# A change to a kernel

A Trainium2 kernel in raw Bass. Each change is traced through the code before it is run; then its result is given, and at the end why.

## The inputs

From the reference program:

~~~python
D_MODEL = 1024
BATCH = 1
SEQ = 512
DEPTH = 2
GRID_W = 64
CTX_LEN = 256
N_MOD = 9
D_FF = 2816
RMS_EPS = 1e-6
A_HEADS = 8
A_KV_HEADS = 2
A_HEAD_DIM = 64
WINDOW = 128
BLOCK = WINDOW
ROPE_BASE = 10000.0
B_HEADS = 4
B_DK = 64
B_DV = 128
B_GATE_RANK = 16
B_GATE_NORM = 16.0
B_CHUNK = 64
POOL_WINDOWS = (2, 4, 8, 16)
POOL_GROUP = D_MODEL // len(POOL_WINDOWS)
A_Q = A_HEADS * A_HEAD_DIM
A_KV = A_KV_HEADS * A_HEAD_DIM
B_QK = B_HEADS * B_DK
B_V = B_HEADS * B_DV
PROJ_SIZES = (A_Q, A_KV, A_KV, B_QK, B_QK, B_V, B_V, 2 * B_GATE_RANK)
PROJ_DIM = A_Q + 2 * A_KV + 2 * B_QK + 2 * B_V + 2 * B_GATE_RANK
MIX_OUT = A_Q + B_V
DEPTH_2 = 1
M_HEADS = 4
M_V_DIM = 128
M_QK_DIM = 64
M_CHUNK = 64
WINDOWS = (128, 512, 2048)
DILATIONS = (1, 4, 16)
ROT_DIM = A_HEAD_DIM // 4
ROPE_THETA = 500000.0
MIX_WIDTH = M_HEADS * M_V_DIM + A_HEADS * A_HEAD_DIM
IN_COLS = sum(IN_SPLITS)
HALF_STEP = 0.5
EPS = 1e-6
NEG_INF = -1e30
_drawn_inputs = setup_inputs
def setup_inputs(seed=0):
    out = dict(first_inputs(seed))
    for name, value in second_inputs(seed + 1).items():
        if name != "x":
            out[name + "_2"] = value
    return out
def setup_inputs(seed=0):
    import zlib
    import numpy as np
    out = dict(_drawn_inputs(seed))
    spreads = {}
    factors = {'b_mod': 3.782,
     'w_a2_f': 4.567,
     'b_a_f': 8.0,
     'w_a2_b': 3.524,
     'b_a_b': 8.0,
     'sink': 8.0,
     'gla_g': 7.691,
     'b_ada_2': 2.859,
     'g_ffn1_2': 8.0,
     'g_mix_2': 8.0,
     'g_q_2': 8.0,
     'g_k_2': 8.0,
     'g_mh_2': 64.0,
     'g_ffn2_2': 23.354,
     'g_final_2': 8.437}
    for name, (base, spread) in spreads.items():
        noise = np.random.default_rng([zlib.crc32(name.encode()), seed]).standard_normal(out[name].shape)
        drawn = base * np.exp(spread * noise) if base else spread * noise
        out[name] = jnp.asarray(drawn.astype(out[name].dtype))
    for name, factor in factors.items():
        out[name] = (out[name] * factor).astype(out[name].dtype)
    return out
~~~

## The kernel

This version passes the check below. Parts that the changes do not touch are left out, as marked.

~~~python
from collections import namedtuple
from contextlib import ExitStack
import numpy as np
import concourse.bass as bass
from concourse import mybir
F32 = mybir.dt.float32
F32R = mybir.dt.float32r
BF16 = mybir.dt.bfloat16
I32 = mybir.dt.int32
ALU = mybir.AluOpType
ACT = mybir.ActivationFunctionType
AXX = mybir.AxisListType.X
D = 1024
T = 512
TC = 256
W = T + TC
FF = 2816
NF = FF // 128
# ... lines 19 to 33 left out
MQ, MK, MV, MO, MG, DQ, DK, DV = 0, 2, 4, 8, 12, 13, 17, 21
NIN2 = 25
Tok = namedtuple("Tok", "sem value")
NONE = Tok(None, 0)
class Sig:
    def __init__(self, sem):
        self.sem, self.n = sem, 0
    def next(self, by=1):
        self.n += by
        return Tok(self.sem, self.n)
class Eng:
    def __init__(self, e):
        self.e, self.passed = e, {}
    def wait_ge(self, sem, value):
        if value > self.passed.get(id(sem), 0):
            self.e.wait_ge(sem, value)
            self.passed[id(sem)] = value
class Step:
    def tensor(self, pe):
        pass
    def scalar(self, act):
        pass
    def vector(self, dve):
        pass
    def gpsimd(self, pool):
        pass
    def sync(self, sp):
        pass
class Load:
    def __init__(self, P, src):
        n = P.nload
        P.nload += 1
        self.src, self.slot = src, n % NRAW
        self.view = P.RAW[:, self.slot, :]
        self.landed = P.raw[self.slot].next(16)
        self.before, P.inslot[self.slot] = P.inslot[self.slot], self
        self.users = []
class LoadStep(Step):
    def __init__(self, ld):
        self.ld = ld
    def sync(self, sp):
        ld = self.ld
        if ld.before is not None:
# ... lines 77 to 82 stand in the diff
        ring.n += 1
        at = n % ring.size
        self.ld = ld
        self.hi, self.lo = ring.WH[:, at, :], ring.WL[:, at, :]
        self.before, ring.at[at] = ring.at.get(at), self
        self.hi_done, self.lo_done = P.s["w_hi"].next(), P.s["w_lo"].next()
        ld.users = [self.hi_done, self.lo_done]
        self.used = NONE
class Ring:
    def __init__(self, WH, WL, size):
        self.WH, self.WL, self.size, self.n, self.at = WH, WL, size, 0, {}
class Split(Step):
    def __init__(self, P, src, ring):
        self.load = LoadStep(Load(P, src))
        self.u = Unit(P, self.load.ld, ring)
    def sync(self, sp):
        self.load.sync(sp)
    def scalar(self, act):
        u = self.u
        act.wait_ge(*u.ld.landed)
        if u.before is not None:
            act.wait_ge(*u.before.used)
        act.e.activation(u.hi, u.ld.view, ACT.Copy).then_inc(u.hi_done.sem, 1)
    def vector(self, dve):
        u = self.u
        dve.wait_ge(*u.hi_done)
        dve.e.tensor_tensor(u.lo, u.ld.view, u.hi.bitcast(F32), ALU.subtract).then_inc(u.lo_done.sem, 1)
def dense(pe, out, u, ws, x, wide, first, last, done=NONE):
# ... lines 111 to 120 left out
class Consts(Step):
    def __init__(self, P):
        self.P = P
        for _ in range(3):
            self.landed = P.s["const"].next(16)
        P.consts = self.landed
        self.silu = [P.s["cond"].next() for _ in range(3)]
        P.cond = self.silu[-1]
    def sync(self, sp):
        P = self.P
        sp.e.dma_start(P.VT[:, :], P.a["vecs"]).then_inc(self.landed.sem, 16)
        sp.e.dma_start(P.K[:, :], P.a["consts"]).then_inc(self.landed.sem, 16)
        sp.e.dma_start(P.SEL6[:, :, :], P.a["sel6"]).then_inc(self.landed.sem, 16)
    def tensor(self, pe):
        pe.wait_ge(*self.landed)
    def vector(self, dve):
        dve.wait_ge(*self.landed)
    def gpsimd(self, pool):
        pool.wait_ge(*self.landed)
    def scalar(self, act):
        act.wait_ge(*self.landed)
        for i, n in enumerate(("c", "c_ctx", "c_2")):
            act.e.activation(self.P.SC[:, :, i], self.P.vec(n, 0, 8), ACT.Silu).then_inc(self.silu[i].sem, 1)
class LoadX(Step):
    def __init__(self, P):
# ... lines 146 to 242 stand in the diff
                dve.wait_ge(*self.sums[j])
            if jj == 1:
                t = dve.e.scalar_tensor_tensor(R[:, 0, :], M, 1.0, g, ALU.add, ALU.mult)
            elif jj == 2 and blk == 1 and third == 1:
                t = dve.e.tensor_tensor(R[:, 2, :], M, P.vec("pool_scale", 0, 8), ALU.mult)
            elif jj == 2:
                t = dve.e.tensor_scalar(R[:, 2, :], M, 1.0 if third == 1 else 0.5, None, ALU.mult)
            if jj:
                t.then_inc(self.ders[j].sem, 1)
class Sums:
    def __init__(self, P, w):
        self.P, self.w = P, w
        self.sq, self.add, self.free, self.ready = {}, {}, {}, {}
    def plan(self, k, ready):
        P = self.P
        self.free[k] = P.safree if k == 0 else P.sqfree[k % 2]
# ... lines 259 to 266 left out
    def square(self, act, k):
        P, w = self.P, self.w
        act.wait_ge(*self.ready[k])
        act.wait_ge(*self.free[k])
        dst = P.SA[:, 0:w] if k == 0 else P.SQ[:, k % 2, 0:w]
        act.e.activation(dst, P.XT[:, k, 0:w], ACT.Square).then_inc(self.sq[k].sem, 1)
        if k == 7:
            act.wait_ge(*self.before)
            act.e.activation(P.ROOT[:, 0:1], P.EPSC[0:6, :], ACT.Sqrt).then_inc(self.root.sem, 1)
    def late(self, dve, k):
# ... lines 277 to 282 left out
    def __init__(self, P, k, sums):
        self.k, self.sums = k, sums
        sums.plan(k, P.x_in)
    def scalar(self, act):
        self.sums.square(act, self.k)
    def vector(self, dve):
        self.sums.late(dve, self.k)
class Newton:
    def __init__(self, P, ss_ready):
        self.ready = ss_ready
        self.v, self.root = P.s["rs_dve"].next(), P.s["rs_act"].next()
        self.inv, self.half, self.prod, self.done = (P.s["rs_dve"].next() for _ in range(4))
    def scalar(self, act, R, V):
        act.wait_ge(*self.v)
        act.e.activation(R, V, ACT.Sqrt).then_inc(self.root.sem, 1)
    def vector(self, dve, R, V, ss, width):
# ... lines 299 to 303 left out
        dve.e.scalar_tensor_tensor(V, V, -0.5, R, ALU.mult, ALU.mult).then_inc(self.half.sem, 1)
        dve.wait_ge(*self.half)
# ... lines 306 to 308 left out
class Rstd(Step):
    def __init__(self, P, nq):
        self.P, self.nq = P, nq
        self.sat, self.read, self.free = P.sat, P.mod_read, P.downfree
        self.summed = P.safree = P.s["rs_sum"].next()
        self.newton = Newton(P, self.summed)
        P.rstd = self.done = P.s["rs_row"].next()
    def tensor(self, pe):
        P = self.P
        out = P.banks[7][0:6, 256:384]
        pe.wait_ge(*self.sat)
        pe.wait_ge(*self.read)
        for q in range(self.nq):
            m = pe.e.matmul(out, P.Z11[:, 5 - q:11 - q], P.SA[:, q * 128:(q + 1) * 128], start=q == 0, stop=True,
                            skip_group_check=q > 0)
        m.then_inc(self.summed.sem, 1)
# ... lines 325 to 330 left out
    def scalar(self, act):
        self.newton.scalar(act, self.P.R6[:, 0:128], self.P.R6[:, 128:256])
    def vector(self, dve):
        P = self.P
        self.newton.vector(dve, P.R6[:, 0:128], P.R6[:, 128:256], P.banks[7][0:6, 256:384], 1024)
class H:
    def __init__(self, HH, HL, HC):
        self.HH, self.HL, self.HC = HH, HL, HC
        self.hi, self.lo = {}, {}
# ... lines 340 to 344 left out
class NormSplit(Step):
    def __init__(self, P, mi, segs, h, after):
        self.P, self.mi, self.segs, self.h, self.after = P, mi, segs, h, after
        self.rstd = P.rstd
        self.order = [(n, k) for n in range(len(segs)) for k in range(8)]
        self.free, self.scaled = {}, {}
# ... lines 351 to 356 left out
        P.downfree = self.scaled[self.order[-1]]
# ... lines 358 to 362 left out
    def scalar(self, act):
        for t in self.after:
            act.wait_ge(*t)
        for n, k in self.order:
            c0, c1, j, t_, hh, hl = self.parts(n, k)
            act.wait_ge(*self.scaled[n, k])
            act.e.activation(hh, t_, ACT.Identity, bias=self.P.mod_b(self.mi, k, j)).then_inc(self.h.hi[k, c0].sem, 1)
    def vector(self, dve):
        P, h = self.P, self.h
# ... lines 372 to 378 left out
        dve.wait_ge(*self.rstd)
# ... lines 380 to 389 left out
class FinalNorm(Step):
    def __init__(self, P, gname, sums):
        self.P, self.gname, self.sums, self.rstd = P, gname, sums, P.rstd
        self.done = []
# ... lines 394 to 399 left out
        P.downfree = self.done[-1]
    def scalar(self, act):
        if self.sums:
            for k in range(8):
                self.sums.square(act, k)
    def vector(self, dve):
        P = self.P
        dve.wait_ge(*self.rstd)
# ... lines 408 to 413 left out
    def sync(self, sp):
        if not self.sums:
            for k in range(8):
                sp.wait_ge(*self.done[k])
                sp.e.dma_start(self.P.a["out"][:, k, :], self.P.XT[:, k, 0:T]).then_inc(self.P.stored.sem, 16)
            sp.wait_ge(*self.P.stored)
class Ffn:
    def __init__(self, P, ctx, mi, segs, h):
        self.P, self.mi, self.segs, self.h = P, mi, segs, h
# ... lines 423 to 425 left out
        sb = lambda n, s, dt: P.sb(ctx, P.name(n), s, dt)
# ... lines 427 to 440 left out
        P = self.P = F.P
        self.F, self.c, self.units = F, c, units
        ns = len(F.segs)
        self.bank, self.free, self.done = {}, {}, {}
# ... lines 445 to 454 left out
        self.copy, self.add, self.silu, self.mul, self.hi, self.lo, self.sfree, self.sxfree = ({} for _ in range(8))
# ... lines 456 to 478 left out
        F, P = self.F, self.P
# ... lines 480 to 507 left out
        F, P, c = self.F, self.P, self.c
# ... lines 509 to 528 left out
        F, P = self.F, self.P
# ... lines 530 to 547 left out
    def __init__(self, F, fs, units, sums=None):
        P = self.P = F.P
        self.F, self.fs, self.units, self.sums = F, fs, units, sums
        self.bank, self.free, self.done, self.evac = {}, {}, {}, {}
# ... lines 552 to 566 left out
        P.downfree = F.dfree[b]
    def tensor(self, pe):
        F, P, fs = self.F, self.P, self.fs
# ... lines 570 to 580 left out
    def scalar(self, act):
        if self.sums:
            for d in range(8):
                self.sums.square(act, d)
    def vector(self, dve):
        F, P = self.F, self.P
# ... lines 587 to 600 left out
        self.P, self.h, self.banks, self.side = P, h, banks, side
        self.free = {b: NONE for b in banks}
# ... lines 603 to 616 left out
        self.free = pr.free[self.b]
        self.out = pr.P.banks[self.b]
        self.done = None
# ... lines 620 to 638 left out
    def __init__(self, pr, p, dst, f, after=(), scale=1.0, bias=None, rows=None, XS=None):
        P = pr.P
        self.P, self.p, self.dst, self.f, self.after, self.scale, self.bias, self.rows = P, p, dst, f, after, scale, bias, rows
        self.ctx = p.c0 > 0
# ... lines 643 to 649 left out
        self.done = P.s["p_out"].next(self.n)
# ... lines 651 to 657 left out
        src = p.out
# ... lines 659 to 679 left out
        P = self.P = pr.P
        self.x, self.ready, self.PR, self.RT, self.TMP, self.tables = x, ready, PR, RT, TMP, tables
        self.b, self.free = pr.sidebank()
        self.turned = P.s["side_mm"].next()
        self.sin, self.cos = P.s["rope"].next(), P.s["rope"].next()
        self.before = P.ropedone
        P.ropedone = self.done = P.s["rope"].next()
        pr.sidefree[self.b] = self.sin
    def tensor(self, pe):
        pe.wait_ge(*self.ready)
        pe.wait_ge(*self.free)
        pe.wait_ge(*self.tables)
        pe.e.matmul(self.P.banks[self.b], self.PR, self.x, start=True, stop=True).then_inc(self.turned.sem, 1)
# ... lines 693 to 703 left out
        P = self.P = pr.P
        self.src, self.n, self.dst, self.ready = src, n, dst, ready
        self.b, self.free = pr.sidebank()
        self.turned = P.vbfree[slot] = P.s["side_mm"].next()
        self.done = pr.sidefree[self.b] = P.s["turn"].next()
        P.turned = self.done
# ... lines 710 to 715 left out
    def vector(self, dve):
        dve.wait_ge(*self.turned)
        dve.e.tensor_copy(self.dst, self.P.banks[self.b][:, 0:self.n * 128].rearrange("p (n f) -> p n f", f=128)).then_inc(self.done.sem, 1)
class Halves(Step):
    def __init__(self, pr, VB, VV, pair, ready):
        P = self.P = pr.P
        self.VB, self.VV, self.pair, self.ready = VB, VV, pair, ready
        self.bank, self.turned, self.done = [], [], []
# ... lines 724 to 729 left out
        P.vbfree[0] = P.vbfree[1] = self.turned[2]
        P.turned = self.done[2]
# ... lines 732 to 743 left out
    def vector(self, dve):
        for q in range(3):
            dve.wait_ge(*self.turned[q])
            dve.e.tensor_copy(self.VV[:, 4 * q:4 * q + 4, self.pair, :],
                              self.P.banks[self.bank[q][0]].rearrange("p (n f) -> p n f", f=128)).then_inc(self.done[q].sem, 1)
class PoolLoad(Step):
    def __init__(self, P, name, pairs, after=()):
        self.pairs, self.after = pairs, after
        for _ in pairs:
            self.landed = P.s[name].next(16)
# ... lines 754 to 756 left out
        for tile, src in self.pairs:
            pool.e.dma_start(tile, src).then_inc(self.landed.sem, 16)
class CopyTable(Step):
    def __init__(self, P, dst, src, landed):
        self.dst, self.src, self.landed = dst, src, landed
        self.done = P.s["table"].next()
    def scalar(self, act):
        act.wait_ge(*self.landed)
        act.e.activation(self.dst, self.src, ACT.Copy).then_inc(self.done.sem, 1)
class MixSplit(Step):
    def __init__(self, P, MIX, MH, ML, ready):
        self.MIX, self.MH, self.ML, self.ready = MIX, MH, ML, ready
        self.hi = [P.s["m_hi"].next() for _ in range(8)]
        self.lo = [P.s["m_lo"].next() for _ in range(8)]
# ... lines 771 to 782 left out
        self.P, self.mi, self.ms, self.d, self.u, self.sums = P, mi, ms, d, unit, sums
        self.b = d % 3
        self.free = bfree.get(self.b, NONE)
        self.done = unit.used = P.s["group"].next()
        self.evac = bfree[self.b] = P.s["out_add"].next()
        sums.plan(d, self.evac)
        P.downfree = NONE
# ... lines 790 to 799 left out
    def scalar(self, act):
        self.sums.square(act, self.d)
    def vector(self, dve):
        P = self.P
# ... lines 804 to 810 left out
        self.P, self.mi, self.H, self.TT, self.PAD, self.after = P, mi, H, TT, PAD, after
        self.rstd = P.rstd
# ... lines 813 to 815 left out
        P.downfree = self.mul[-1]
# ... lines 817 to 824 left out
        P = self.P
# ... lines 826 to 839 left out
        self.P, self.ph, self.g, self.tiles, self.landed = P, ph, g, tiles, landed
# ... lines 841 to 843 left out
        self.bank = [2 * (g % 2) + o for o in range(2)]
        self.free = [bfree.get(b, NONE) for b in self.bank]
        self.done = [P.s["group"].next() for _ in range(2)]
        plfree[g] = self.done[1]
    def tensor(self, pe):
        P, PL, WP = self.P, self.tiles["PL"], self.tiles["WP"]
# ... lines 850 to 860 left out
        PAD = ph.PAD
# ... lines 862 to 888 left out
        self.P, self.mi, self.grp, self.o, self.sums = P, mi, grp, o, sums
# ... lines 890 to 892 left out
    def scalar(self, act):
        self.sums.square(act, self.k)
    def vector(self, dve):
        P = self.P
# ... lines 897 to 903 left out
        self.P, self.QA, self.KA, self.VA, self.MIX = P, QA, KA, VA, MIX
        self.IDB, self.ML = CB[:, 0:128], CB[:, 128:384]
        sb = lambda n, s: P.sb(ctx, P.name(n), s, F32)
        self.PP, self.PT, self.ON = sb("P", [128, 2, 640]), sb("PT", [128, 3, 640]), sb("ON", [128, 2, 512])
        self.MX, self.NM, self.DEN, self.ES = (sb(n, [128, 2, 8]) for n in ("MX", "NM", "DEN", "ES"))
        self.SK, self.NSK, self.SD = sb("SK", [128, 8]), sb("NSK", [128, 8]), sb("SD", [8, 8])
        self.units = [(n, j, par) for n in range(4) for j in range(4) for par in range(2)]
        self.score, self.trans, self.pv, self.out = {}, {}, {}, {}
# ... lines 912 to 918 left out
        self.diag, self.spread = s.next(), w.P.s["win_mm"].next()
        self.copied, self.done = s.next(), s.next()
        w.sink = w.ofree = self.done
        w.ptpfree = []
    def tensor(self, pe):
        pe.wait_ge(*self.diag)
        P = self.w.P
        pe.e.matmul(P.banks[6][:, 0:8], P.ONE[0:8, :], self.w.SD[:, :], start=True, stop=True).then_inc(self.spread.sem, 1)
    def vector(self, dve):
        w, P = self.w, self.w.P
# ... lines 929 to 937 left out
        P = w.P
# ... lines 939 to 953 left out
        bl, nk, wide, view = self.view()
        rows = slice(64 * par, 64 * par + 64)
# ... lines 956 to 966 left out
        bl, nk, wide, view = self.view()
# ... lines 968 to 1165 left out
    def __init__(self, g, d, p):
        self.g, self.d, self.p, self.ready = g, d, p, g.gate[d, p]
        self.done = g.P.s["gla_dve"].next()
        g.scan[d, p] = self
# ... lines 1170 to 1192 left out
    def __init__(self, g, d):
        self.g, self.d, self.q = g, d, g.exps[d]
        self.done = self.q.tq = g.P.s["gla_dve"].next()
    def vector(self, dve):
        g = self.g
        dve.wait_ge(*self.q.exp)
        dve.e.scalar_tensor_tensor(g.QT[:, self.d, :, :], g.GQt[:, :, :], 0.125, g.E, ALU.mult, ALU.mult).then_inc(self.done.sem, 1)
class GlaK(Step):
    def __init__(self, g, d):
        self.g, self.d, self.q = g, d, g.exps[d]
        self.exp = self.q.kexp = g.P.s["gla_act"].next()
    def scalar(self, act):
        g = self.g
        act.wait_ge(*self.q.tq)
        act.e.activation(g.E, g.GN[self.d][:, :, 0:T], ACT.Exp, scale=0.0625).then_inc(self.exp.sem, 1)
class GlaKMul(Step):
    def __init__(self, g, d):
        self.g, self.d, self.q = g, d, g.exps[d]
        self.done = self.q.tk = g.P.s["gla_dve"].next()
    def vector(self, dve):
        g = self.g
        dve.wait_ge(*self.q.kexp)
        dve.e.tensor_tensor(g.KT[:, self.d, :, :], g.GKt[:, :, 0:T], g.E, ALU.mult).then_inc(self.done.sem, 1)
# ... lines 1216 to 1231 left out
    def __init__(self, g, d):
        self.g, self.ready = g, g.ended
        self.done = g.endexp = g.P.s["gla_act"].next()
    def scalar(self, act):
        act.wait_ge(*self.ready)
        act.e.activation(self.g.KE[:, :, :], self.g.KE[:, :, :], ACT.Exp, scale=0.0625).then_inc(self.done.sem, 1)
class GlaKE(Step):
    def __init__(self, g, d):
        self.g, self.ready = g, g.endexp
        self.done = g.kedone = g.P.s["gla_dve"].next()
    def vector(self, dve):
        g = self.g
        dve.wait_ge(*self.ready)
        dve.e.tensor_tensor(g.KE[:, :, :], g.KE[:, :, :], g.GKt[:, :, :], ALU.mult).then_inc(self.done.sem, 1)
# ... lines 1246 to 1344 left out
    def __init__(self, g, c):
        self.g, self.c = g, c
        self.done = g.P.s["gla_mm"].next()
        g.outs[c] = self
# ... lines 1349 to 1475 left out
    def __init__(self, SQ, RS, TM, RT, PR, landed, gained):
        self.SQ, self.RS, self.TM, self.RT, self.PR, self.landed, self.gained = SQ, RS, TM, RT, PR, landed, gained
        self.sqfree = self.rsfree = self.tmpfree = NONE
class QGain(Step):
    def __init__(self, P, GQ8, after):
        self.P, self.GQ8, self.after = P, GQ8, after
        self.done = P.s["rope"].next()
    def vector(self, dve):
        for t in self.after:
            dve.wait_ge(*t)
        dve.e.tensor_scalar(self.GQ8[:, :], self.P.vec("g_q_2"), 0.125, None, ALU.mult).then_inc(self.done.sem, 1)
# ... lines 1487 to 1517 left out
    def __init__(self, m):
        self.m = m
        self.t = [m.P.s["ml_act"].next() for _ in range(6)]
        m.gates = self.t[4:6]
# ... lines 1522 to 1570 left out
    def scalar(self, act):
        m, ab = self.m, self.m.EM[:, self.d, :]
        act.wait_ge(*self.sc.t[4])
        act.e.activation(ab, ab, ACT.Exp, scale=-1.0).then_inc(self.em.sem, 1)
# ... lines 1575 to 1652 left out
class MlSum(Step):
# ... lines 1654 to 1659 left out
    def tensor(self, pe):
# ... lines 1661 to 1670 left out
        pe.e.matmul(m.P.banks[3][0:36, full], m.OH[:, 35 - c:71 - c], a, start=n == 0, stop=True,
                    skip_group_check=n > 0).then_inc(self.done.sem, 1)
# ... lines 1673 to 1699 left out
    def scalar(self, act):
        m, d = self.m, self.d
        act.wait_ge(*self.last)
        act.e.activation(m.U[:, d, :], m.P.banks[3][32 * d:32 * d + 4, :], ACT.Abs).then_inc(self.abs.sem, 1)
# ... lines 1704 to 1710 left out
class MlQuot(Step):
# ... lines 1712 to 1725 left out
    def vector(self, dve):
        m, h = self.m, self.h
        for d in range(2):
            x = m.NUM[:, d * 4 + h, :]
            dve.wait_ge(*self.spread[d])
# ... lines 1731 to 1735 left out
class MlSquare(Step):
# ... lines 1737 to 1748 left out
    def tensor(self, pe):
# ... lines 1750 to 1753 left out
        pe.e.matmul(m.P.banks[0][0:4, :], m.OH[:, 35 - h:39 - h], m.A[:, h, :], start=h == 0, stop=True,
                    skip_group_check=h > 0).then_inc(self.sum.sem, 1)
class MlNewton(Step):
    def __init__(self, m):
        self.m = m
        self.newton = m.newton = Newton(m.P, m.sqsum)
    def scalar(self, act):
        self.newton.scalar(act, self.m.U[:, 0, :], self.m.MG[:, 0, :])
    def vector(self, dve):
        self.newton.vector(dve, self.m.U[:, 0, :], self.m.MG[:, 0, :], self.m.P.banks[0][0:4, :], 128)
class MlOut(Step):
# ... lines 1765 to 1771 left out
    def tensor(self, pe):
# ... lines 1773 to 1775 left out
        pe.e.matmul(m.P.banks[self.b], m.SEL[:, h, :], m.U[:, 0, :], start=True, stop=True).then_inc(self.spread.sem, 1)
    def vector(self, dve):
        m, h = self.m, self.h
        x = m.NUM[:, h, :]
        dve.wait_ge(*self.spread)
        dve.e.scalar_tensor_tensor(x, x, m.P.vec("g_mh_2", h), m.P.banks[self.b], ALU.mult, ALU.mult).then_inc(self.scaled.sem, 1)
# ... lines 1782 to 1794 left out
class DilCount(Step):
    def __init__(self, w, v):
        self.w, self.v, self.sc = w, v, w.score[v]
        self.done = w.P.s["dil_cnt"].next()
        w.count[v] = self
    def vector(self, dve):
        w, sc = self.w, self.sc
        o, s = 384 - 128 * sc.n, sc.n % 2
        x = w.PP[:, self.v % 3, :]
        dve.wait_ge(*sc.exp)
        dve.wait_ge(*w.landed)
        dve.wait_ge(*sc.statfree)
        dve.e.scalar_tensor_tensor(x, x, 1.0, w.CM[:, o:o + 512], ALU.mult, ALU.mult,
                                   accum_out=w.DEN[:, s, sc.hs:sc.hs + 1]).then_inc(self.done.sem, 1)
class DilScore(Step):
# ... lines 1810 to 1820 left out
    def tensor(self, pe):
# ... lines 1822 to 1828 left out
        pe.e.matmul(b, w.CB[:, 0:128], w.CB[:, 128 + o:128 + o + 512], start=False, stop=True,
                    skip_group_check=True).then_inc(self.scored.sem, 1)
# ... lines 1831 to 1836 left out
    def scalar(self, act):
# ... lines 1838 to 1841 left out
        act.e.activation(w.PP[:, self.u % 3, :], w.P.banks[4 + self.u % 2], ACT.Exp,
                         bias=w.NM[:, s, self.hs:self.hs + 1]).then_inc(self.exp.sem, 1)
class DilTrans(Step):
# ... lines 1845 to 1858 left out
    def scalar(self, act):
# ... lines 1860 to 1862 left out
        act.e.activation(w.PT[:, self.v % 3, :], w.P.banks[6], ACT.Copy).then_inc(self.done.sem, 1)
# ... lines 1864 to 1895 left out
class DilOut(Step):
# ... lines 1897 to 1902 left out
    def tensor(self, pe):
        w, P = self.w, self.w.P
        pe.wait_ge(*self.pv.normed)
# ... lines 1906 to 1909 left out
    def scalar(self, act):
        w = self.w
        act.wait_ge(*self.turned)
        act.e.activation(w.MIX[:, 4:8, self.n * 128:(self.n + 1) * 128],
                         w.P.banks[6].rearrange("p (c t) -> p c t", t=128), ACT.Copy).then_inc(self.done.sem, 1)
class Begin(Step):
    def __init__(self, after):
        self.after = list(after)
    def tensor(self, pe):
        for t in self.after:
            pe.wait_ge(*t)
    def scalar(self, act):
        for t in self.after:
            act.wait_ge(*t)
    def vector(self, dve):
        for t in self.after:
            dve.wait_ge(*t)
# ... lines 1927 to 1930 left out
    def __init__(self, nc, ctx):
        super().__init__()
        self.nc, self.ctx = nc, ctx
# ... lines 1934 to 1936 left out
class Program:
    def __init__(self, nc, ctx, a):
# ... lines 1939 to 1944 left out
        self.wide = [ctx.enter_context(nc.psum_tensor(f"ps{i}", [128, 1024], F32)) for i in range(4)]
        self.banks = [t[:, o:o + 512] for t in self.wide for o in (0, 512)]
        self.XT = self.sb(ctx, "XT", [128, 8, W], F32)
        self.RAW = self.sb(ctx, "RAW", [128, NRAW, 1024], F32)
        self.VT = self.sb(ctx, "VT", [128, NV], F32)
        self.K = self.sb(ctx, "K", [128, 268], F32)
        self.ONE, self.ID = self.K[:, 0:128], self.K[:, 128:256]
        self.Z11, self.EPSC = self.K[:, 256:267], self.K[:, 267:268]
# ... lines 1953 to 1958 stand in the diff
        self.ring = Ring(WH, WL, NUNIT)
# ... lines 1960 to 1974 stand in the diff
        return self.nc.alloc_sbuf_tensor_at(self.name(name), shape, dt, offset=self.ring_at + offset)
    def name(self, s):
        return f"{s}_{self.stage}"
    def vec(self, name, i=0, n=1):
        o = VOFF[name] + i
        return self.VT[:, o:o + n]
# ... lines 1981 to 1986 left out
    def add(self, step):
        self.steps.append(step)
        return step
    def scope(self):
        self.stage += 1
        return ExitStack()
    def split(self, srcs):
        return [self.add(Split(self, src, self.ring)).u for src in srcs]
    def new_ring(self):
# ... lines 1996 to 2017 stand in the diff
            more = jobs[j + 1] if j + 1 < len(jobs) and isinstance(jobs[j + 1][0], ModRow) else None
            if isinstance(job[0], ModRow):
                if job[1] not in job[0].ld:
                    self.add(ModLoad(*job))
                if more:
# ... lines 2023 to 2054 stand in the diff
    def norm_split(self, ctx, mi, segs, after):
        h = self.norm_tiles(ctx, len(segs) == 2)
# ... lines 2057 to 2081 stand in the diff
                jobs += extra[:n]
# ... lines 2083 to 2089 stand in the diff
    def advance(self, lag):
        lag[:] = [g for g in lag if next(g, "end") != "end"]
    def follow(self, lag, g):
        next(g)
        lag.append(g)
    def projection(self, pr, w, chunks, segs_of, evac, lag):
        def job(chs):
# ... lines 2097 to 2111 left out
    def out_projection(self, mi, w, MIX, ready, following):
        with self.scope() as ctx:
# ... lines 2114 to 2120 left out
            def job(d):
# ... lines 2122 to 2133 left out
    def mixer_pool(self, mi, after, following):
        PAD = 8
        w = T + 2 * PAD
        a = self.a
        with self.scope() as ctx:
# ... lines 2139 to 2149 left out
            plfree, bfree, late = {}, {}, []
            for g in range(4):
# ... lines 2152 to 2155 left out
                late = [grp]
            for o in range(2):
                last = self.add(PoolAdd(self, mi, grp, o, bfree, sums))
        return [last.evac]
    def mixer_ab(self, mi, after, following):
        a = self.a
        with self.scope() as outer:
# ... lines 2163 to 2170 left out
            with ExitStack() as ctx:
# ... lines 2172 to 2190 left out
                def halves(pair):
# ... lines 2192 to 2276 left out
    def mixer_hybrid(self, mi, after, following):
        a = self.a
        with self.scope() as outer:
# ... lines 2280 to 2284 left out
            with ExitStack() as ctx:
# ... lines 2286 to 2307 left out
                def evac(p):
# ... lines 2309 to 2321 left out
                    elif ch < DV:
                        X, i, gain = (DQt, ch - DQ, GQ8[:, :]) if ch < DK else (DKt, ch - DK, self.vec("g_k_2"))
# ... lines 2324 to 2338 left out
    def mlstm(self, m):
# ... lines 2340 to 2350 left out
        before = None
        for h in range(4):
            self.add(MlMask(m, h))
            for j in range(4):
# ... lines 2355 to 2360 left out
                before = x
                yield
        for d in range(2):
            last = self.add(MlSum(m, before, d))
# ... lines 2365 to 2389 left out
                    self.add(DilOut(w, (u - 2) // 8))
            yield
    def plan(self):
        a = self.a
        X, XC = [(0, T, 0)], [(0, T, 0), (T, W, 1)]
# ... lines 2395 to 2413 stand in the diff
    def emit(self):
        block = self.ctx.enter_context(self.nc.Block())
        @block.sync
        def _(eng):
            sp = Eng(eng)
            for step in self.steps:
                step.sync(sp)
        @block.tensor
        def _(eng):
# ... lines 2423 to 2426 left out
        def _(eng):
# ... lines 2428 to 2431 left out
        def _(eng):
# ... lines 2433 to 2436 left out
        def _(eng):
# ... lines 2438 to 2450 left out
def constants():
# ... lines 2452 to 2487 left out
    jj, ii = (np.arange(128) % 64)[:, None, None], np.arange(64)[None, None, :]
# ... lines 2489 to 2512 left out
def arrange(i):
    f = {}
    vecs = []
    for name, n in VEC:
# ... lines 2517 to 2527 left out
        else:
            v = feat(v.reshape(-1))
        assert v.shape == (128, n), name
        vecs.append(v)
    f["vecs"] = np.ascontiguousarray(np.concatenate(vecs, axis=1))
# ... lines 2533 to 2540 stand in the diff
        f[n] = i[n].reshape(2, NF, 128, D)
    f["w_gu1_2"] = cols(i["w_gu1_2"][0])
    f["w_gu2_2"] = cols(i["w_gu2_2"][0])
    f["w_down1_2"] = i["w_down1_2"].reshape(NF, 128, D)
    f["w_down2_2"] = i["w_down2_2"].reshape(NF, 128, D)
    f["pool_w"] = np.ascontiguousarray(i["w_pool"][0].reshape(4, 2, 128, 256).transpose(2, 0, 1, 3))
# ... lines 2547 to 2579 left out
~~~

## The check

Each version is built for the chip and then run in the instruction-level simulator with its race detector on. The run must end, and the outputs must be finite and agree with the reference within bounds. A version can fail by a data race, a semaphore race, a deadlock, NaN or inf, wrong values, a read of memory that it has not written, or a refusal by the build. The simulator fills memory that was never written with NaN and refuses most reads of bytes that still belong to an earlier tile.

## Change 1, to the kernel above

~~~diff
--- before.py
+++ after.py
@@ -77,6 +77,15 @@
             for t in ld.before.users:
                 sp.wait_ge(*t)
         sp.e.dma_start(ld.view, ld.src).then_inc(ld.landed.sem, 16)
+class LoadByAct(Step):
+    def __init__(self, ld):
+        self.ld = ld
+    def scalar(self, act):
+        ld = self.ld
+        if ld.before is not None:
+            for t in ld.before.users:
+                act.wait_ge(*t)
+        act.e.dma_start(ld.view, ld.src).then_inc(ld.landed.sem, 16)
 class Unit:
     def __init__(self, P, ld, ring):
         n = ring.n
@@ -146,97 +155,100 @@
         self.P = P
         for _ in range(2):
             P.x_in = self.landed = P.s["x_in"].next(16)
-    def sync(self, sp):
+    def scalar(self, act):
         P = self.P
-        sp.e.dma_start(P.XT[:, :, 0:T], P.a["x_in"]).then_inc(self.landed.sem, 16)
-        sp.e.dma_start(P.XT[:, :, T:W], P.a["ctx_in"]).then_inc(self.landed.sem, 16)
+        act.e.dma_start(P.XT[:, :, 0:T], P.a["x_in"]).then_inc(self.landed.sem, 16)
+        act.e.dma_start(P.XT[:, :, T:W], P.a["ctx_in"]).then_inc(self.landed.sem, 16)
+class Diag(Step):
+    def __init__(self, P, cond, dst):
+        self.P, self.cond, self.dst = P, cond, dst
+        self.done = P.s["sp_diag"].next()
+    def vector(self, dve):
+        P = self.P
+        dve.wait_ge(*P.cond)
+        dve.e.tensor_tensor(self.dst.rearrange("p (k n) -> p k n", n=128),
+                            P.ID.rearrange("p (o n) -> p o n", o=1).broadcast_to([128, 8, 128]),
+                            P.SC[:, :, self.cond:self.cond + 1].broadcast_to([128, 8, 128]), ALU.mult).then_inc(self.done.sem, 1)
+class Spread(Step):
+    def __init__(self, P, diag, half, bank, after=()):
+        self.P, self.diag, self.bank, self.after = P, diag, bank, after
+        self.dst = diag.dst[:, half * 512:(half + 1) * 512]
+        self.summed, self.done = P.s["sp_mm"].next(), P.s["sp_out"].next()
+    def tensor(self, pe):
+        P = self.P
+        for t in self.after:
+            pe.wait_ge(*t)
+        pe.wait_ge(*self.diag.done)
+        pe.e.matmul(P.banks[self.bank], P.ONE, self.dst, start=True, stop=True).then_inc(self.summed.sem, 1)
+    def scalar(self, act):
+        act.wait_ge(*self.summed)
+        act.e.activation(self.dst, self.P.banks[self.bank], ACT.Copy).then_inc(self.done.sem, 1)
 class ModRow:
     def __init__(self, P, blk, row):
         self.P, self.blk, self.row = P, blk, row
-        self.conds = (0, 1) if blk == 0 and row < 5 else ((0,) if blk < 2 else (2,))
-        self.slots = (0, 1) if len(self.conds) == 2 else (row % 2,)
-        src = P.a["w_mod"][blk] if blk < 2 else P.a["w_ada_2"]
-        self.src = [src[k * 128:(k + 1) * 128, row * D:(row + 1) * D] for k in range(8)]
-        self.ld, self.acc = {}, {}
+        self.conds = [P.CC, P.CX] if blk == 0 and row < 5 else [P.CC]
+        self.src = [P.a["w_modt"][blk, row * 8 + f] for f in range(8)]
+        self.ld, self.dots = {}, []
 class ModLoad(LoadStep):
-    def __init__(self, r, k):
-        r.ld[k] = Load(r.P, r.src[k])
-        super().__init__(r.ld[k])
-class ModAdd(Step):
-    def __init__(self, r, k):
-        self.r, self.k, self.P = r, k, r.P
-        self.first = not r.acc
-        self.prev = [r.acc.get(n) for n in r.slots]
-        self.free = [r.P.accfree[n] for n in r.slots]
-        for n in r.slots:
-            r.acc[n] = r.P.s["mod_acc"].next()
-        self.done = [r.acc[n] for n in r.slots]
-        r.ld[k].users = list(self.done)
-    def vector(self, dve):
-        P, r, k = self.P, self.r, self.k
-        dve.wait_ge(*r.ld[k].landed)
-        dve.wait_ge(*P.cond)
-        for i, (n, c) in enumerate(zip(r.slots, r.conds)):
-            acc, sc = P.ACC[:, n, :], P.SC[:, k, c:c + 1]
-            if self.first:
-                dve.wait_ge(*self.free[i])
-                t = dve.e.tensor_scalar(acc, r.ld[k].view, sc, None, ALU.mult)
-            else:
-                dve.wait_ge(*self.prev[i])
-                t = dve.e.scalar_tensor_tensor(acc, r.ld[k].view, sc, acc, ALU.mult, ALU.add)
-            t.then_inc(self.done[i].sem, 1)
+    def __init__(self, r, f):
+        r.ld[f] = Load(r.P, r.src[f])
+        super().__init__(r.ld[f])
+class ModDot(Step):
+    def __init__(self, r, f):
+        self.r, self.f, self.P = r, f, r.P
+        self.free = r.P.dotfree[r.row % 2]
+        self.before = r.P.dotted
+        self.spread = [r.P.spread, r.P.spread_x]
+        self.done = [r.P.s["mod_dot"].next() for _ in r.conds]
+        r.P.dotted = self.done[-1]
+        r.dots.append(self.done[-1])
+        r.ld[f].users = [self.done[-1]]
+    def vector(self, dve):
+        P, r, f = self.P, self.r, self.f
+        dve.wait_ge(*r.ld[f].landed)
+        dve.wait_ge(*self.free)
+        dve.wait_ge(*self.before)
+        for j, tile in enumerate(r.conds):
+            dve.wait_ge(*self.spread[j])
+            if j:
+                dve.wait_ge(*self.done[0])
+            dve.e.scalar_tensor_tensor(P.DUMP[:, :], r.ld[f].view, 1.0, tile[:, :], ALU.mult, ALU.mult,
+                                       accum_out=P.DOT[:, r.row % 2, j, f:f + 1]).then_inc(self.done[j].sem, 1)
 class ModMul(Step):
-    def __init__(self, r, k, first):
-        self.r, self.k, self.P, self.first = r, k, r.P, first
-        self.done = r.P.s["mod_mm"].next()
-        r.ld[k].users = [self.done]
-    def tensor(self, pe):
-        P, r, k = self.P, self.r, self.k
-        pe.wait_ge(*r.ld[k].landed)
+    def __init__(self, P, ld, row, k):
+        self.P, self.ld, self.row, self.k = P, ld, row, k
+        self.done = P.s["mod_mm"].next()
+        ld.users = [self.done]
+    def tensor(self, pe):
+        P, k = self.P, self.k
+        pe.wait_ge(*self.ld.landed)
         pe.wait_ge(*P.cond)
         for f in range(8):
-            o = r.row * 16 + 2 * f
-            m = pe.e.matmul(P.banks[7][:, o:o + 2], r.ld[k].view[:, f * 128:(f + 1) * 128], P.SC[:, k, 0:2],
-                            start=self.first and f == 0, stop=True, skip_group_check=True)
+            o = self.row * 16 + 2 * f
+            m = pe.e.matmul(P.banks[7][:, o:o + 2], self.ld.view[:, f * 128:(f + 1) * 128], P.SC[:, k, 0:2],
+                            start=k == 0 and f == 0 and self.row == 0, stop=True, skip_group_check=True)
         m.then_inc(self.done.sem, 1)
-class ModReduce(Step):
-    def __init__(self, r, onto=False):
-        self.r, self.P, self.onto = r, r.P, onto
-        self.read = r.P.mod_read
-        self.acc = [r.acc[n] for n in r.slots]
-        self.done = []
-        for n in r.slots:
-            self.done.append(r.P.s["mod_mm"].next())
-            r.P.accfree[n] = self.done[-1]
-    def tensor(self, pe):
-        P, r = self.P, self.r
-        pe.wait_ge(*self.read)
-        for i, n in enumerate(r.slots):
-            pe.wait_ge(*self.acc[i])
-            for f in range(8):
-                o = (r.row % 2) * 16 + 2 * f + i
-                m = pe.e.matmul(P.banks[7][:, o:o + 1], P.ACC[:, n, f * 128:(f + 1) * 128], P.ONE[:, 0:1],
-                                start=not self.onto, stop=True, skip_group_check=self.onto)
-            m.then_inc(self.done[i].sem, 1)
 class ModDone(Step):
-    def __init__(self, r, done):
-        P = self.P = r.P
-        self.r, self.done = r, done
-        self.third, self.jj = r.row // 3, r.row % 3
-        self.i = 3 * r.blk + self.third
+    def __init__(self, P, blk, row, nc, done, first=False):
+        self.P, self.blk, self.row, self.done, self.first = P, blk, row, done, first
+        self.third, self.jj = row // 3, row % 3
+        self.i = 3 * blk + self.third
         self.sums, self.ders = [], []
-        for _ in r.conds:
+        for _ in range(nc):
             self.sums.append(P.s["mod"].next())
-            P.mod_read = self.sums[-1]
+            if first:
+                P.mod_read = self.sums[-1]
             self.ders.append(P.s["mod"].next() if self.jj else None)
+        if not first:
+            P.dotfree[row % 2] = self.sums[-1]
         P.modt[self.i, self.jj] = self.ders[-1] or self.sums[-1]
     def vector(self, dve):
-        P, r, jj, third, blk = self.P, self.r, self.jj, self.third, self.r.blk
-        bias = P.vec("b_mod" if blk < 2 else "b_ada_2", (blk if blk < 2 else 0) * 72 + 8 * r.row, 8)
+        P, jj, third, blk, row = self.P, self.jj, self.third, self.blk, self.row
+        bias = P.vec("b_mod" if blk < 2 else "b_ada_2", (blk if blk < 2 else 0) * 72 + 8 * row, 8)
         g = P.vec("norm_g", 24 * blk + 8 * third, 8) if blk < 2 else P.vec(("g_ffn1_2", "g_mix_2", "g_ffn2_2")[third], 0, 8)
         dve.wait_ge(*self.done)
-        for j in range(len(r.conds)):
-            pv = P.banks[7][:, (r.row % 2) * 16 + j:(r.row % 2) * 16 + 16:2]
+        for j in range(len(self.sums)):
+            pv = P.banks[7][:, row * 16 + j:row * 16 + 16:2] if self.first else P.DOT[:, row % 2, j, :]
             M, R = P.MOD[:, self.i, j, 8 * jj:8 * jj + 8], P.DER[:, self.i, :, 8 * j:8 * j + 8]
             dve.e.tensor_tensor(M, pv, bias, ALU.add).then_inc(self.sums[j].sem, 1)
             if jj:
@@ -1953,6 +1965,10 @@
         self.MOD = self.sb(ctx, "MOD", [128, 9, 2, 24], F32)
         self.DER = self.sb(ctx, "DER", [128, 9, 3, 16], F32)
         self.SC = self.sb(ctx, "SC", [128, 8, 3], F32)
+        self.ROOT, self.rooted = self.sb(ctx, "ROOT", [6, 8], F32), NONE
+        self.DOT = self.sb(ctx, "DOT", [128, 2, 2, 8], F32)
+        pad = -nc.sbuf_base % 128
+        self.PAD = self.sb(ctx, "PAD", [128, pad // 4], F32) if pad else None
         self.ring_at = nc.sbuf_base
         WH = self.sb(ctx, "WH", [128, NUNIT, 1024], F32R)
         WL = self.sb(ctx, "WL", [128, NUNIT, 1024], F32R)
@@ -1960,15 +1976,14 @@
         self.SQ = self.sb(ctx, "SQ", [128, 2, W], F32)
         self.SA = self.sb(ctx, "SA", [128, W], F32)
         self.R6 = self.sb(ctx, "R6", [6, 256], F32)
-        self.ROOT, self.rooted = self.sb(ctx, "ROOT", [6, 16], F32), NONE
         self.SEL6 = self.sb(ctx, "SEL6", [6, 6, 128], F32)
         self.safree, self.sqfree, self.sat = NONE, [NONE, NONE], NONE
         self.mod_read, self.modt, self.rstd, self.downfree = NONE, {}, NONE, NONE
-        self.accfree = [NONE, NONE]
+        self.dotfree, self.dotted = [NONE, NONE], NONE
         self.ropedone = self.turned = NONE
         self.vbfree = {0: NONE, 1: NONE}
-        self.late = []
-        self.units = self.first = None
+        self.units = None
+        self.spread = self.spread_x = NONE
     def sb(self, ctx, name, shape, dt):
         return ctx.enter_context(self.nc.sbuf_tensor(name, shape, dt))
     def over_ring(self, name, shape, dt, offset):
@@ -1996,22 +2011,15 @@
         self.ring = Ring(self.over_ring("WH", [128, NUNIT, 1024], F32R, 0),
                          self.over_ring("WL", [128, NUNIT, 1024], F32R, NUNIT * 4096), NUNIT)
     def row_jobs(self, blk, rows):
-        return [(r, k) for r in (ModRow(self, blk, row) for row in rows) for k in range(8)]
-    def finish_rows(self, rows):
-        for r in rows:
-            reduced = self.add(ModReduce(r))
-            self.add(ModDone(r, reduced.done[-1]))
-    def row(self, r, k):
-        if k not in r.ld:
-            self.add(ModLoad(r, k))
-        if k == 0 and any(n in x.slots for x in self.late for n in r.slots):
-            self.finish_rows(self.late)
-            self.late = []
-        self.add(ModAdd(r, k))
-        if k == 7:
-            self.late.append(r)
+        return [(r, f) for r in (ModRow(self, blk, row) for row in rows) for f in range(8)]
+    def row(self, r, f):
+        if f not in r.ld:
+            self.add(ModLoad(r, f))
+        self.add(ModDot(r, f))
+        if f == 7:
+            self.add(ModDone(self, r.blk, r.row, len(r.conds), r.dots[-1]))
     def stage_of(self, jobs, following):
-        main = [j for j in jobs if not isinstance(j[0], ModRow)]
+        main = [j for j in jobs if isinstance(j[0], list)]
         units, self.units = self.units or self.split(main[0][0]), None
         at = 0
         for j, job in enumerate(jobs):
@@ -2023,32 +2031,35 @@
                     self.add(ModLoad(*more))
                 self.row(*job)
                 continue
+            if isinstance(job[0], Diag):
+                self.spread_half(*job)
+                continue
             at += 1
             ahead = self.split(main[at][0]) if at < len(main) else (self.split(following) if following else None)
             if more:
                 self.add(ModLoad(*more))
-            rows, self.late = self.late, []
             job[1](units)
             units = ahead
-            self.finish_rows(rows)
         self.units = units
-        rows, self.late = self.late, []
-        self.finish_rows(rows)
     def mod_first(self):
-        rows = [ModRow(self, 0, 0), ModRow(self, 0, 1)]
-        done = []
-        for r in rows:
-            for k in range(8):
-                self.add(ModLoad(r, k))
-                if r.row == 1 and k == 1:
-                    self.add(LoadX(self))
-                self.add(ModMul(r, k, r.row == 0 and k == 1) if k % 2 else ModAdd(r, k))
-            done = self.add(ModReduce(r, onto=True)).done[-1]
+        lds = {(row, k): Load(self, self.a["w_mod"][row, k]) for row in range(2) for k in range(8)}
+        muls = []
+        for i, (row, k) in enumerate(lds):
+            self.add((LoadByAct if i % 2 else LoadStep)(lds[row, k]))
+            if i == 5:
+                self.add(LoadX(self))
+            muls.append((row, k))
+            if i > 4:
+                self.add(ModMul(self, lds[muls[0]], *muls.pop(0)))
+        while muls:
+            last = self.add(ModMul(self, lds[muls[0]], *muls.pop(0)))
+        return last
+    def first_sums(self, last):
         sums = Sums(self, W)
         for k in range(8):
             self.add(SumX(self, k, sums))
-        for r in rows:
-            self.add(ModDone(r, done))
+        for row in range(2):
+            self.add(ModDone(self, 0, row, 2, last.done, first=True))
     def norm_tiles(self, ctx, two):
         sb = lambda n, s: self.sb(ctx, self.name(n), s, F32R)
         return H(sb("HH", [128, 8, T]), sb("HL", [128, 8, T]), sb("HC", [128, 8, 2 * TC]) if two else None)
@@ -2057,25 +2068,29 @@
         self.add(Rstd(self, segs[-1][1] // 128))
         self.add(NormSplit(self, mi, segs, h, after))
         return h
-    def ffn(self, mi, segs, wi, wo, after, following, extra=(), early=()):
-        extra = list(extra)
+    def ffn(self, mi, segs, wi, wo, after, following, blk=None, rows=(), early=()):
         with self.scope() as ctx:
-            if not early:
-                self.ACC, self.accfree = self.sb(ctx, self.name("ACC"), [128, 2, D], F32), [NONE, NONE]
+            self.DUMP = self.sb(ctx, self.name("DUMP"), [128, D], BF16)
+            if rows and not early:
+                self.CC = self.sb(ctx, self.name("CC"), [128, D], F32)
             F = Ffn(self, ctx, mi, segs, self.norm_split(ctx, mi, segs, after))
             sums = Sums(self, F.w)
-            groups = [[0]] + [list(range(i, i + 3)) for i in range(1, NF, 3)]
+            groups = [[0, 1], [2, 3]] + [list(range(i, i + 3)) for i in range(4, NF, 3)]
             def up(c):
                 return ([wi[c], wi[NF + c]], lambda units: self.add(Up(F, c, units)))
             def down(fs):
                 def run(units):
                     self.over = self.add(Down(F, fs, units, sums if fs[-1] == NF - 1 else None)).done[7, len(segs) - 1]
                 return ([wo[f] for f in fs], run)
-            jobs = []
+            jobs, halves = [], []
+            if rows and not early:
+                diag = self.add(Diag(self, 2 if blk == 2 else 0, self.CC[:, :]))
+                halves = [(diag, i) for i in range(2)]
+            early, extra = self.row_jobs(blk, early), self.row_jobs(blk, rows)
             for c in range(NF):
                 jobs.append(up(c))
                 if c < 2:
-                    jobs += early[4 * c:4 * c + 4]
+                    jobs += early[4 * c:4 * c + 4] + halves[c:c + 1]
                 while groups and groups[0][-1] < c and c > 2:
                     jobs.append(down(groups.pop(0)))
                 n = -(-len(extra) // max(NF - 4 - c, 1)) if c > 1 else 0
@@ -2083,7 +2098,10 @@
                 extra = extra[n:]
             jobs += [down(g) for g in groups]
             self.stage_of(jobs, following)
-        return [self.over] + self.accfree
+        return [self.over]
+    def spread_half(self, diag, half):
+        step = self.add(Spread(self, diag, half, 7, [self.spread] if half else [self.rstd]))
+        self.spread = step.done
     def final_norm(self, gname, again):
         self.add(Rstd(self, T // 128))
         self.add(FinalNorm(self, gname, Sums(self, T) if again else None))
@@ -2395,19 +2413,22 @@
         first = lambda w: [w[0], w[NF]]
         self.add(Consts(self))
         with self.scope() as sc:
-            self.ACC = self.sb(sc, self.name("ACC"), [128, 2, D], F32)
-            self.mod_first()
+            self.CC, self.CX = (self.sb(sc, self.name(n), [128, D], F32) for n in ("CC", "CX"))
+            last = self.mod_first()
+            diag = [self.add(Diag(self, n, t[:, :])) for n, t in enumerate((self.CC, self.CX))]
+            self.spread, self.spread_x = ([self.add(Spread(self, diag[n], i, 2 * n + i)) for i in range(2)][1].done for n in range(2))
+            self.first_sums(last)
             self.units = self.split(first(a["ffn1_wi"][0]))
             over = self.ffn(0, XC, a["ffn1_wi"][0], a["ffn1_wo"][0], [], [a["w_in"][GZ], a["w_in"][AV]],
-                            self.row_jobs(0, (3, 4, 5, 6, 7, 8)), self.row_jobs(0, (2,)))
+                            0, (3, 4, 5, 6, 7, 8), (2,))
         over = self.mixer_ab(1, over, first(a["ffn2_wi"][0]))
-        over = self.ffn(2, X, a["ffn2_wi"][0], a["ffn2_wo"][0], over, first(a["ffn1_wi"][1]), self.row_jobs(1, (0, 1, 2)))
-        over = self.ffn(3, X, a["ffn1_wi"][1], a["ffn1_wo"][1], over, None, self.row_jobs(1, (3, 4, 5, 6, 7, 8)))
+        over = self.ffn(2, X, a["ffn2_wi"][0], a["ffn2_wo"][0], over, first(a["ffn1_wi"][1]), 1, (0, 1, 2))
+        over = self.ffn(3, X, a["ffn1_wi"][1], a["ffn1_wo"][1], over, None, 1, (3, 4, 5, 6, 7, 8))
         over = self.mixer_pool(4, over, first(a["ffn2_wi"][1]))
-        over = self.ffn(5, X, a["ffn2_wi"][1], a["ffn2_wo"][1], over, first(a["w_gu1_2"]), self.row_jobs(2, (0, 1, 2)))
+        over = self.ffn(5, X, a["ffn2_wi"][1], a["ffn2_wo"][1], over, first(a["w_gu1_2"]), 2, (0, 1, 2))
         self.final_norm("final_g", True)
         over = self.ffn(6, X, a["w_gu1_2"], a["w_down1_2"], over, [a["w_in_2"][MG], a["w_in_2"][DQ]],
-                        self.row_jobs(2, (3, 4, 5, 6, 7, 8)))
+                        2, (3, 4, 5, 6, 7, 8))
         over = self.mixer_hybrid(7, over, first(a["w_gu2_2"]))
         self.ffn(8, X, a["w_gu2_2"], a["w_down2_2"], over, None)
         self.final_norm("g_final_2", False)
@@ -2533,8 +2554,9 @@
     tr = lambda x: np.ascontiguousarray(x[0].T.reshape(8, 128, -1).transpose(1, 0, 2))
     f["x_in"] = tr(i["x"])
     f["ctx_in"] = tr(i["ctx"])
-    f["w_mod"] = i["w_mod"]
-    f["w_ada_2"] = i["w_ada_2"][0]
+    w = i["w_mod"][0][:, 0:2 * D].reshape(8, 128, 2, D)
+    f["w_mod"] = np.ascontiguousarray(w.transpose(2, 0, 1, 3))
+    f["w_modt"] = np.stack([w.T.reshape(72, 128, D) for w in (i["w_mod"][0], i["w_mod"][1], i["w_ada_2"][0])])
     for n in ("ffn1_wi", "ffn2_wi"):
         f[n] = np.stack([cols(i[n][l]) for l in range(2)])
     for n in ("ffn1_wo", "ffn2_wo"):
~~~

### Trace

1. Hunks in order.
- `LoadByAct`: a `RAW` load issued from the ACT queue, semaphore `raw[slot]`.
- `LoadX` moves from SP to ACT.
- New `Diag` and `Spread` fill `CC`/`CX` through a PSUM bank; semaphores `sp_diag`, `sp_mm`, `sp_out`.
- `ModAdd`/`ModReduce` become `ModDot` (`DUMP`, `DOT`, `mod_dot`); `ModMul` and `ModDone` take new arguments.
- `ROOT` moves and shrinks; `DOT` and `PAD` are added before `ring_at`.
- `accfree` and `late` go; `dotfree`, `dotted`, `spread`, `spread_x` come.
- `row`, `stage_of`, `mod_first`, `first_sums` are rewritten.
- `ffn` allocates `DUMP` and `CC`, regroups Down, uses bank 7 in `spread_half`, returns `[self.over]` only.
- `plan` and `arrange`: `w_mod`, `w_modt` layouts.

2. `mod_first` builds all 16 `Load`s at once, slot `n % NRAW`. Do the issue waits cycle? Load i waits on the users of load i−NRAW, read at emit time: ModMul i−NRAW on PE, which waits only on `landed` and `P.cond`. The silus precede every `LoadByAct` on ACT, so the chain runs strictly downward in i. SP and ACT may share a slot's semaphore, but load i issues only after its predecessor was consumed, so one DMA per slot is in flight. `LoadX` puts two DMAs on `x_in` and the only token is 32. `NRAW` is left out; the argument holds for any value.

3. ModMul accumulation. Row 0 writes bank 7 columns 0..15, row 1 columns 16..31. `start` is set only at k=0, f=0, row 0. The Trainium skill, "PSUM — Partial Sum Buffer", allows this: one first matmul clears the bits, later groups on disjoint columns overwrite, then add. The Spreads use banks 0..3. `ModDone(first=True)` reads `row*16+j::2` after `last.done`, and `Rstd` waits `P.mod_read` before its `start` on bank 7. `w_mod[row,k]` is `[128, D]` of rows k·128.., columns row·D.., matching the lhsT slices.

4. Values. `Diag` gives `dst[p,k,n] = ID[p,n]·SC[p,k,cond]`; the ones matmul gives `SC[n,k]` at column k·128+n on all partitions. `w_modt[blk, row*8+f]` has output features on partitions and 1024 inputs along the free axis. The dot lands in `DOT[:, row%2, j, f]`, the layout `ModDone` reads. Conditions: block 1 uses 0, block 2 uses 2, as the old `conds`. ModDot has two SBUF inputs both at partition 0, and the `accum_out` form matches `DilCount` except for the bf16 `DUMP`; the Trainium skill does not say whether a narrow output is refused there. Its DVE page gives fp32 internal compute.

5. Spread writes back over `diag.dst`. ACT waits `summed`, which follows the PE read of that half; the halves are disjoint. ModDot waits the second half's `done`; both copies run on the ACT FIFO and `sp_out` counts 2 only after both complete. In `plan`, `spread` is value 2 and `spread_x` value 4. Banks 0..3 are then reused by `Up` without a token. `Rstd` on PE waits `P.sat`, which derives from ACT squares issued after the four copies; those squares carry no wait on `sp_out`. The order rests on ACT's in-order queue and on the semaphore chain behind `P.sat`.

6. `DUMP` and `DOT` chains. Each ModDot waits `before` (the previous dot) and, for j=1, `done[0]`. Row 2 f=0 has `free` NONE; row 4 waits row 2's `sums[-1]`; row 3 uses slot 1. `ModDone` waits `dots[-1]`, the f=7 dot, which chains over all earlier ones. Inside a stage these close.

7. `spread_half` on bank 7. Jobs: up0, spread 0, up1, spread 1. Half 0 waits `self.rstd`, read during `stage_of` after `Rstd` was added, so `rs_row`. The lines that read bank 7 and increment `rs_row` (299–308, 325–330) are left out; the token is allocated after the Newton tokens. Half 1 waits half 0's copy. Does the next `Rstd` overwrite bank 7 columns 256:384 before the copy of half 1 ends? It waits `sat`; the last Down's DVE work follows ModDots that waited `spread`, so the order is transitive. Whether `Up`/`Down` use bank 7 is left out; the removed `ModReduce` wrote it in the same phase. `P.mod_read` now stays at the first rows' token, and no later ModDone reads PSUM.

8. `Diag` writes a fresh `CC` in `ffn` 2, 3, 5, 6. Its only wait is `dve.wait_ge(*P.cond)`; it does not wait on `after`. `CC` is allocated second in the scope, on bytes the previous stage held (4 KiB at offset 2 KiB, after `DUMP`). Are the earlier users of those bytes finished? On DVE, `NormSplit.vector` precedes it and waits `self.rstd`. That follows `Rstd`, which waits `sat`, the sum of squares of XT chunk 7, which follows the previous stage's last `evac`, which follows its last PE group. PE matmuls complete in program order, so all earlier PE readers and their producers are behind that chain. `ffn` 6 has `final_norm` and another `Rstd` in front too. The old `ACC` relied on this too, with `accfree` reset to NONE.

9. Dropping `accfree` from the return. It guarded the PE reads of `ACC`. The last readers of `CC` and the writers of `DUMP` are DVE ModDots. `n = ceil(len(extra)/max(18−c,1))`: 48 jobs give 3 at c=2, 3 at c=10, and the last 3 at c=17; 24 jobs end no later than c=17. Downs at c=19 and after the loop follow on DVE. `self.over` is a Down `done` token; Down's bank waits come from DVE evacuations later than those dots, though those lines are left out. ModDone for the last row precedes them as well.

10. Groups: [0,1], [2,3], [4..6], …, [19..21], all 22 chunks. [0,1] is emitted at c=3, so chunk 3's Up is added before it: four chunks pending. Old code: [1,2,3] popped at c=4, chunks 1..4 pending, also four; [4..6] at c=7 as before. The depth does not grow. Early row 2 jobs finish after up1, so the gate `modt` exists before the first Down. [2,3] follows at c=4 right behind; units per Down stay at most 3.

11. Space. The first scope holds `CC`+`CX` 8 KiB as `ACC` did, plus `DUMP` 2 KiB, `DOT` 128 B and `PAD` under 128 B; the later `ffn` stages with rows hold 6 KiB against 8 KiB. The total is not printed. `PAD` aligns `ring_at` to 128; `pad // 4` is whole. The semaphore names `sp_*`, `mod_dot` and input `w_modt` need declarations in lines left out and unchanged; whether `P.s` and `a` create them on demand cannot be seen.

12. No printed line forces a failure. Possible faults in order: a build refusal (2 KiB growth, undeclared names), then a race on banks 0..3 from step 5 or on `CC` from step 8. The riskiest new access is the `Diag` write of `CC`, closed by `dve.wait_ge(*self.rstd)` in `NormSplit.vector` ahead of it. The forecast is a pass.

Verdict before the run: it passes the check (chance of passing: 62 in 100).

### Result

The version read memory that it had not written, or went out of bounds.

~~~text
RuntimeError: Attempt to read data for sbuf tensor CC_1 (id: 22) accessed memory that's potentially conflicting with
  - DUMP_12 (line 1988, 
~~~

## Trying a fix

The read is of `CC_1`, id 22, the `CC` of the first scope. `DUMP_12` is the other tensor, and line 1988, the `return` of `sb`, belongs to it; the message is cut after that. Counting calls of `scope()` (likely one per mixer and one per `out_projection`) makes stage 12 `ffn(8, ...)`, which has no rows. Yet the new `ModDot.vector` writes `P.DUMP[:, :]`, looked up by `emit` after `plan` has rebound `DUMP` in every `ffn`. So every dot writes `DUMP_12`. It is first in its scope, likely on the bytes where `CC_1` starts, so a dot spoils 2 KiB that the next dot reads. A repair can bind the stage's own tile when the step is built, as `ModRow` does with `P.CC`; `Diag` and `Spread` already keep their `dst`.

~~~diff
--- before.py
+++ after.py
@@ -199,4 +199,5 @@
         self.free = r.P.dotfree[r.row % 2]
         self.before = r.P.dotted
+        self.dump = r.P.DUMP
         self.spread = [r.P.spread, r.P.spread_x]
         self.done = [r.P.s["mod_dot"].next() for _ in r.conds]
@@ -213,5 +214,5 @@
             if j:
                 dve.wait_ge(*self.done[0])
-            dve.e.scalar_tensor_tensor(P.DUMP[:, :], r.ld[f].view, 1.0, tile[:, :], ALU.mult, ALU.mult,
+            dve.e.scalar_tensor_tensor(self.dump[:, :], r.ld[f].view, 1.0, tile[:, :], ALU.mult, ALU.mult,
                                        accum_out=P.DOT[:, r.row % 2, j, f:f + 1]).then_inc(self.done[j].sem, 1)
 class ModMul(Step):
~~~

`row` builds each `ModDot` inside its `ffn` scope, so `self.dump` is a live tile apart from `CC` and `CX`. No space or semaphore is added, and the build already fitted. Writes now fall on each stage's own bytes, after earlier users held back by `NormSplit` on DVE. The remaining risk is a fault that the stop hid: the reuse of banks 0 to 3 or 7, or the handover of `CC` bytes. A pass is more likely than not. Chance of passing: 77 in 100.

The patched version passed the check.

The run confirms the lookup at emit time; the patched version was not run on a chip. The patch cures the fault: each dot writes its own stage's `DUMP`, and the rest of the change stays as it was. One wording in the cause needs correcting: where a row has two conditions, the very next dot reads `CX`, and the following `ModDot` reads `CC` again. The stage count rests partly on left-out lines, since the calls of `out_projection` are not printed; the try marks this only by "likely". No other printed place needs mending.

## Why change 1 failed

The rule comes from the code. `plan` builds every step before `emit` calls the engine methods, so an attribute of `P` read in `vector` names whatever was assigned last.

The passing kernel also read `P.ACC` at emit time. There `ACC` was the first allocation, of one size, in the opening scope and in each `ffn` that allocated it, so every stage using it had likely reserved the same bytes.

A chip would be harmed too (not run): packed bf16 products replace half the condition vector, and the later dots against `CC` in block 0's rows 2 to 8 are wrong.

The trace in hindsight. Step 6 went wrong. It traced the `DUMP` chain through semaphores only and ended "Inside a stage these close", assuming that `P.DUMP` meant the current stage's tile. Step 2 had noted "read at emit time" for `users`, but no step applied that to `P.DUMP`.

Three printed facts showed the fault:
- `P.DUMP[:, :]` stands in `vector`, whereas `self.conds` is captured in `__init__`.
- `self.DUMP = self.sb(...)` runs in every `ffn`.
- `CC` is allocated first in `plan`'s scope.

Step 8 examined the placement of `CC` only in `ffn` 2, 3, 5 and 6 and skipped the opening scope, where `CC` likely holds the base. Step 11 counted the first stage's `DUMP`, which is allocated but never written. Step 12 looked for a build refusal or a race and missed this overwrite, so its forecast of a pass failed.

The counts in steps 9 and 10 hold. The accesses behind the two races suspected in step 12 (banks 0..3, the `Diag` write) are the same in the patched version, and the check reported no race there.

To carry over. In a kernel that plans all steps first and emits later, check each new `P.<tile>` read inside an engine method against every reassignment of that attribute. It resolves to the last tile assigned, so that tile's bytes must be compared with what is live in each earlier scope.
